# A change to a kernel

A Trainium2 kernel in raw Bass. Each change is traced through the code before it is run; then its result is given, and at the end why.

## The inputs

From the reference program:

~~~python
D_MODEL = 1024
BATCH = 1
SEQ = 512
DEPTH = 2
HEAD_DIM = 64
EPS = 1e-6
N_BRANCH = 3
CONV_WIDTH = D_MODEL
CONV_KERNEL = 31
RET_HEADS = 4
RET_QK_DIM = D_MODEL // RET_HEADS
RET_V_DIM = 2 * RET_QK_DIM
RET_CHUNK = 128
RET_THETA = 10000.0
ATTN_HEADS = D_MODEL // HEAD_DIM
ATTN_KV_HEADS = 4
ATTN_WINDOW = 128
ATTN_BLOCK = 128
ROPE_THETA = 500000.0
ROPE_DIM = HEAD_DIM // 4
IN_SPLITS = (
    2 * CONV_WIDTH,
    CONV_WIDTH,
    RET_HEADS * RET_QK_DIM,
    RET_HEADS * RET_QK_DIM,
    RET_HEADS * RET_V_DIM,
    RET_HEADS * RET_V_DIM,
    ATTN_HEADS * HEAD_DIM,
    ATTN_KV_HEADS * HEAD_DIM,
    ATTN_KV_HEADS * HEAD_DIM,
    ATTN_HEADS * HEAD_DIM,
    N_BRANCH * D_MODEL,
)
IN_WIDTH = sum(IN_SPLITS)
DEPTH_2 = 1
CHUNK = 64
GM_BLOCK = 128
GM_GROUP_DIM = 128
GM_WIDTH = D_MODEL
GM_GROUPS = GM_WIDTH // GM_GROUP_DIM
HG_DK = 128
HG_DV = 128
HG_HEADS = D_MODEL // 128
HG_KWIDTH = HG_HEADS * HG_DK
HG_WIDTH = HG_HEADS * HG_DV
HG_CHUNK = 16
def setup_inputs(seed=0):
    out = dict(first_inputs(seed))
    for name, value in second_inputs(seed + 1).items():
        if name != "x":
            out[name + "_2"] = value
    return out
def setup_inputs(seed=0):
    import zlib
    import numpy as np
    out = dict(_drawn_inputs(seed))
    spreads = {}
    factors = {'conv_b': 3.066,
     'conv_ln_g': 5.144,
     'conv_ln_b': 5.909,
     'q_norm_g': 8.0,
     'k_norm_g': 8.0,
     'attn_sink': 8.0}
    for name, (base, spread) in spreads.items():
        noise = np.random.default_rng([zlib.crc32(name.encode()), seed]).standard_normal(out[name].shape)
        drawn = base * np.exp(spread * noise) if base else spread * noise
        out[name] = __import__('jax').numpy.asarray(drawn.astype(out[name].dtype))
    for name, factor in factors.items():
        out[name] = (out[name] * factor).astype(out[name].dtype)
    return out
~~~

## The kernel

This version passes the check below. Parts that the changes do not touch are left out, as marked.

~~~python
import concourse.bass as bass
from concourse import mybir
from contextlib import ExitStack
P = 128
T = 512
PRIMED = 1
D = 1024
NT = D // P
DEPTH = 2
TAPS = 31
PAD = TAPS // 2
EARLY, EARLY_GLU, EARLY_PIECE = 4, 8, 12
# ... lines 13 to 23 left out
LAYER_GROUPS = 39
LAYER_USES = 49
GLU, QKV0, RET, RET3, ATT, ATT_OUT, CONV_GATE, CONV_OUT, RET_GATE, W_OUT = (
# ... lines 27 to 41 left out
U_A, U_B, U_C, U_VT, U_SG, U_T, U_VF, U_DT = 0, 2048, 4096, 6144, 8192, 10240, 12288, 13312
def build(nc, ins, out, xsave):
    f32, f32r, i16, i32 = mybir.dt.float32, mybir.dt.float32r, mybir.dt.int16, mybir.dt.int32
    A = mybir.ActivationFunctionType
    O = mybir.AluOpType
    AX = mybir.AxisListType.X
    ctx = ExitStack()
    with ctx:
        def sb(name, shape, dt=f32):
            return ctx.enter_context(nc.sbuf_tensor(name, shape, dt))
        raw = sb("raw", [P, 2, NT * P])
        whi = sb("whi", [P, 4, NT * P], f32r)
        wlo = sb("wlo", [P, 4, NT * P], f32r)
        hhi = sb("hhi", [P, NT, T], f32r)
        hlo = sb("hlo", [P, NT, T], f32r)
# ... lines 57 to 62 left out
        ident = sb("ident", [P, P])
        ones = sb("ones", [P, P])
# ... lines 65 to 69 left out
        sm = sb("sm", [P, 112])
        lbs = sb("lbs", [P, 40])
        U = sb("U", [P, U_SIZE])
        gem = ctx.enter_context(nc.psum_tensor("gem", [P, 4, T], f32))
        xp = ctx.enter_context(nc.psum_tensor("xp", [P, 4, T], f32))
# ... lines 75 to 83 left out
        QK, OT, ST, SG, TT, VF = (tiles(U_A, 4), tiles(U_B, 4), tiles(U_C, 4), tiles(U_SG, 4),
                                  tiles(U_T, 4), tiles(U_VF, 2))
        VT = tiles(U_VT, 4)
# ... lines 87 to 90 left out
        QR = [U[:, a:a + T] for a in (U_A + 2 * T, U_A + 3 * T, U_C, U_C + T,
# ... lines 92 to 94 left out
        PB = [[U[:, U_T:U_T + T], U[:, U_T + T:U_T + 2 * T]],
# ... lines 96 to 104 left out
        KT, VTK = tiles(11 * T, 4, P), tiles(12 * T, 4, P)
        KES, QDS = (dict(zip(SEGMENTS, [first] + [U[:, n * T:(n + 1) * T] for n in rest]))
                    for first, rest in ((KE, (14, 16, 18)), (QD, (15, 17, 19))))
        SS = tiles(20 * T, 3, P)
# ... lines 109 to 113 left out
        VG = XC = tiles(0, 8)
# ... lines 115 to 117 left out
        GB = U[:, U_T + 1024:U_T + 2048].rearrange("p (a b) -> p a b", a=NT)
        VNT = tiles(U_VF, 2)
        GW2 = tiles(U_SG + 1024, 2)
        NEGLG, NSK, DW = sm[:, 0:8], sm[:, 8:24], sm[:, 24:56]
        EPS, EPS5, ONE = sm[:, 56:57], sm[:, 57:58], sm[:, 58:59]
# ... lines 123 to 128 stand in the diff
        raw_in = [sem(f"raw_in{i}") for i in range(2)]
        hi_done, lo_done, slab_done = sem("hi_done"), sem("lo_done"), sem("slab_done")
        evac = [sem(f"evac{b}") for b in range(4)]
        const_in, x_in, x_out, tab_in, vec_in = (sem(n) for n in ("const_in", "x_in", "x_out", "tab_in", "vec_in"))
        x_first = [sem(f"x_first{i}") for i in range(4)]
        gm_in, gb_in, p_in, out_done = (sem(n) for n in ("gm_in", "gb_in", "p_in", "out_done"))
        consts, passed = sem("consts"), sem("passed")
        sq_ready, sq_added, sq_sum, ssq, rstd = (sem(n) for n in ("sq_ready", "sq_added", "sq_sum", "ssq", "rstd"))
        ln_part, ln_mean, ln_cent, ln_rest, ln_off, ln_dsq, ln_var, ln_mul, ln_out = (sem(n) for n in (
            "ln_part", "ln_mean", "ln_cent", "ln_rest", "ln_off", "ln_dsq", "ln_var", "ln_mul", "ln_out"))
# ... lines 139 to 148 stand in the diff
            "s_done", "m_ready", "p_exp", "r_ready", "p_ready0", "p_ready1"))
        t_done, t_ready, ao_done, ao_read, th_ready = (sem(n) for n in (
            "t_done", "t_ready", "ao_done", "ao_read", "th_ready"))
        csum, cmean, cssq, cvar, crstd, cn, cs = (sem(n) for n in (
            "csum", "cmean", "cssq", "cvar", "crstd", "cn", "cs"))
        lb_arg, lb_exp, lb_ready = (sem(n) for n in ("lb_arg", "lb_exp", "lb_ready"))
        f_ready, lf_ready, scan_done, gap_ready, eb_ready, gap_exp, ke_ready, qd_ready = (sem(n) for n in (
            "f_ready", "lf_ready", "scan_done", "gap_ready", "eb_ready", "gap_exp", "ke_ready", "qd_ready"))
        klev_ready, lev_ready = sem("klev_ready"), sem("lev_ready")
        hg_t, hg_tr, hg_sc, hg_sel, hg_p, hg_up, hg_inter = (sem(n) for n in (
            "hg_t", "hg_tr", "hg_sc", "hg_sel", "hg_p", "hg_up", "hg_inter"))
        hg_osq, hg_var, hg_rstd = sem("hg_osq"), sem("hg_var"), sem("hg_rstd")
        vn_ready, vn_t, vnt_ready, gm_done, gm_read = (sem(n) for n in (
            "vn_ready", "vn_t", "vnt_ready", "gm_done", "gm_read"))
        sg_used = sem("sg_used")
        block = ctx.enter_context(nc.Block())
        def apart(eng):
            eng.sem_inc(passed, 1)
        @block.sync
        def _(sp):
# ... lines 169 to 173 left out
            with sp.Fori(1, N_SLABS // 2) as g:
                for s in range(2):
                    sp.wait_ge(lo_done, g * 2 + (s - 1))
# ... lines 177 to 183 left out
        def _(pool):
            pool.memset(ones[:, :], 1.0).then_inc(consts, 1)
# ... lines 186 to 190 left out
            def low(G, k):
# ... lines 192 to 196 left out
                part.then_inc(lo_done, 1)
            def probabilities(L, t):
                c = t % 3
                pool.wait_ge(r_ready, L * 16 + t // 3 * 2 + c)
                for hf in range(2):
                    last = pool.tensor_scalar(PB[c][hf], PB[c][hf], REC[c][:, hf:hf + 1], None, O.mult)
                last.then_inc(p_ready1, 1)
# ... lines 204 to 226 left out
        def _(pe):
            pe.sem_inc(slab_done, 1)
            pe.wait_ge(consts, 1)
            def gemm(G, k, outs, first=None):
                pe.wait_ge(lo_done, G * 4 + (k + 1))
                for bank, uses, terms in outs:
                    pe.wait_ge(evac[bank], uses + PRIMED)
                    for n, (r, hi, lo) in enumerate(terms):
                        if first is not None:
                            pe.wait_ge(first[0], first[1] + (n + 1))
                        wh = whi[:, k % 4, r * P:(r + 1) * P]
                        wl = wlo[:, k % 4, r * P:(r + 1) * P]
# ... lines 239 to 241 left out
                        mm = pe.matmul(o, wl, hi, start=False, stop=(n == len(terms) - 1))
                mm.then_inc(slab_done, 1)
            def full(G, k, uses, hi, lo, n=NT, first=None, k0=0):
                gemm(G, k, [(k % 4, uses + (k - k0) // 4, [(r, hi[:, r, :], lo[:, r, :]) for r in range(n)])], first)
            def hslab(G, k, uses, first=None, k0=0):
                full(G, k, uses, hhi, hlo, first=first, k0=k0)
            def zslab(G, k, uses, first=None, n=NT, k0=0):
                full(G, k, uses, zhi, zlo, n, first, k0)
            def abreast(G, ks, uses, first, k0=0):
                for r in range(NT):
                    pe.wait_ge(h_ready, first + (r + 1))
                    for k in ks:
                        if r == 0:
                            pe.wait_ge(lo_done, G * 4 + (k + 1))
                            pe.wait_ge(evac[k % 4], uses + (k - k0) // 4 + PRIMED)
                        wh, wl = (w[:, k % 4, r * P:(r + 1) * P] for w in (whi, wlo))
# ... lines 258 to 260 left out
                        mm = pe.matmul(o, wl, hhi[:, r, :], start=False, stop=(r == NT - 1))
                        if r == NT - 1:
                            mm.then_inc(slab_done, 1)
# ... lines 264 to 266 left out
            def square_sum(n, bank):
                pe.wait_ge(sq_sum, n + 1)
                pe.matmul(xp[:, bank, :], ones[:, :], TT[:, 2, :], start=True, stop=False)
                pe.wait_ge(sq_ready, 8 * n + 8)
                pe.matmul(xp[:, bank, :], ones[:, :], TT[:, 1, :], start=False, stop=True).then_inc(ssq, 1)
            def mean_sum(n):
                pe.wait_ge(ln_part, n + 1)
                pe.matmul(xp[:, 0, :], ones[:, :], TT[:, 3, :], start=True, stop=True).then_inc(ln_mean, 1)
            def shifted_sums(n, last):
                pe.wait_ge(ln_rest, (0, None, 1, 2)[n] + 1)
                pe.matmul(xp[:, 1, :], ones[:, :], TT[:, 3, :], start=True, stop=False)
                pe.wait_ge(ln_cent, 8 * n + 8)
                pe.matmul(xp[:, 1, :], ones[:, :], last, start=False, stop=True).then_inc(ln_off, 1)
                square_sum(DEPTH + n, 2)
            def layer(L):
                g0, u0 = L * LAYER_GROUPS, L * LAYER_USES
                square_sum(L, 0)
                abreast(g0 + GLU[0], range(3), u0 + GLU[1], L * 8)
                hslab(g0 + GLU[0], 3, u0 + GLU[1])
                if L == 0:
                    pe.wait_ge(const_in, 16 * 6)
# ... lines 288 to 314 stand in the diff
                        mm = pe.matmul(xp[:, 2 + j % 2, :], QK[:, 2 + r, j * P:(j + 1) * P], QK[:, r, :],
                                       start=(r == 0), stop=(r == 1))
# ... lines 317 to 322 stand in the diff
                    for j in range(4):
                        mm = pe.matmul(xp[:, v % 2, :], VT[:, j, v * P:(v + 1) * P], ST[:, j, :],
                                       start=(j == 0), stop=(j == 3))
                    mm.then_inc(pv_done, 1)
                def gates(G, u, hd):
                    hslab(G, 0, u)
                    scores(hd, 0)
                    scores(hd, 1)
                    hslab(G, 1, u)
                    scores(hd, 2)
                    scores(hd, 3)
                    hslab(G, 2, u)
                    pv(hd, 0)
                    pv(hd, 1)
# ... lines 337 to 380 stand in the diff
                def a_turn(n):
                    pe.wait_ge(a_kn, L * 10 + n + 1)
                    pe.matmul(xp[:, 1, :], rot[:, :], NORMED[n], start=True, stop=True).then_inc(a_rot, 1)
                hslab(G + 2, 0, u + 2)
                pe.wait_ge(conv_done, L * 4 + 4)
                for v in range(2):
                    pe.wait_ge(evac[2 + v], u + 2 + PRIMED)
                    for tb in range(4):
                        mm = pe.transpose(xp[:, 2 + v, tb * P:(tb + 1) * P],
                                          VF[:, v, tb * P:(tb + 1) * P], ident[:, :])
                    mm.then_inc(vt_done, 1)
                for k in range(1, 4):
                    hslab(G + 2, k, u + 2)
# ... lines 394 to 401 left out
                G, u = g0 + ATT[0], u0 + ATT[1]
                def rows(k, a, b):
                    bank, use = (k, u) if k < 4 else (3, u + (k - 3))
                    for r in range(a, b):
                        if r == 0:
                            pe.wait_ge(lo_done, G * 4 + (k + 1))
                            pe.wait_ge(evac[bank], use + PRIMED)
                        wh, wl = (w[:, k % 4, r * P:(r + 1) * P] for w in (whi, wlo))
                        o = gem[:, bank, :]
                        pe.matmul(o, wh, hhi[:, r, :], start=(r == 0), stop=False)
                        pe.matmul(o, wh, hlo[:, r, :], start=False, stop=False)
                        mm = pe.matmul(o, wl, hhi[:, r, :], start=False, stop=(r == NT - 1))
                        if r == NT - 1:
                            mm.then_inc(slab_done, 1)
                def qk(t):
                    p, c = t // 3, t % 3
                    pr = p // 4
                    pe.wait_ge(a_rope, L * 10 + 3 + p)
                    if t == 0:
                        pe.wait_ge(evac[0], u + 1 + PRIMED)
# ... lines 422 to 428 stand in the diff
                        lo, hi = max(n - 1, 0), min(n + 2, 4)
                        for hf in range(2):
                            rows = slice(hf * 64, hf * 64 + 64)
                            mm = pe.matmul(scores_of(t, hf)[:, cols], QR[p][rows, n * P:(n + 1) * P],
                                           KA[rows, pr, lo * P:hi * P], start=True, stop=True)
                    mm.then_inc(s_done, 1)
                def turn_p(t):
# ... lines 436 to 442 left out
                    for hf in range(2):
                        if t:
                            pe.wait_ge(t_ready, L * 48 + (t - 1) * 2 + hf + 1)
                        for b in range(4 if c == 0 else 3):
                            cols = slice(b * P, (b + 1) * P)
                            mm = pe.transpose(xp[:, hf, cols], PB[c][hf][:, cols], ident[:, :])
                        mm.then_inc(t_done, 1)
                def a_pv(t):
# ... lines 451 to 455 left out
                    for n, cols in spans(c):
                        lo, hi = max(n - 1, 0), min(n + 2, 4)
                        for j in range(lo, hi):
                            at = cols.start + (j - lo) * P
                            for hf in range(2):
                                d = slice(hf * 64, hf * 64 + 64)
                                mm = pe.matmul(xp[d, 3, n * P:(n + 1) * P],
                                               VTA[:, j, pr * P + hf * 64:pr * P + hf * 64 + 64], PT[t % 2][hf][:, at:at + P],
                                               start=(j == lo), stop=(j == hi - 1))
                    mm.then_inc(ao_done, 1)
# ... lines 466 to 537 left out
            def head_products(p, G, u, cuts):
                def rows(a, b):
                    for n in range(a, b):
# ... lines 541 to 544 left out
                        wh, wl = (w[:, k, r * P:(r + 1) * P] for w in (whi, wlo))
                        pe.matmul(gem[:, k, :], wh, hhi[:, r, :], start=(r == 0), stop=False)
                        pe.matmul(gem[:, k, :], wh, hlo[:, r, :], start=False, stop=False)
                        mm = pe.matmul(gem[:, k, :], wl, hhi[:, r, :], start=False, stop=(r == NT - 1))
                        if r == NT - 1:
                            mm.then_inc(slab_done, 1)
                def score(bank, keys, queries):
                    for tb in range(4):
                        c = slice(tb * P, (tb + 1) * P)
                        mm = pe.matmul(xp[:, bank, c], keys[:, c], queries[:, c], start=True, stop=True)
# ... lines 555 to 558 left out
                for n, src in enumerate((KES[P], VFH)):
                    for tb in range(4):
                        mm = pe.transpose(xp[:, n, tb * P:(tb + 1) * P], src[:, tb * P:(tb + 1) * P], ident[:, :])
# ... lines 562 to 574 left out
                for tb in range(3):
                    mm = pe.matmul(xp[:, 2, tb * P:(tb + 1) * P], KT[:, tb, :], VTK[:, tb, :], start=True, stop=True)
# ... lines 577 to 582 left out
                for tb in range(1, 4):
                    c = slice(tb * P, (tb + 1) * P)
                    mm = pe.matmul(xp[:, 3, c], SS[:, tb - 1, :], QDS[P][:, c], start=False, stop=(tb == 3),
# ... lines 586 to 611 left out
            def spatial(i):
# ... lines 613 to 615 left out
                for tb in range(4):
                    mm = pe.matmul(xp[:, 2 + i % 2, tb * P:(tb + 1) * P], VNT[:, i % 2, tb * P:(tb + 1) * P],
                                   GW[:, i, :], start=True, stop=True)
                mm.then_inc(gm_done, 1)
            for i in range(NT):
                hslab(BLOCK_G + GM_U, i, BLOCK_U + GM_U)
                pe.wait_ge(vn_ready, i + 1)
                for tb in range(4):
                    mm = pe.transpose(xp[:, i % 2, tb * P:(tb + 1) * P], VG[:, i, tb * P:(tb + 1) * P], ident[:, :])
                mm.then_inc(vn_t, 1)
# ... lines 626 to 637 left out
            for k in range(2):
                pe.wait_ge(lo_done, Gp * 4 + (k + 1))
                pe.wait_ge(h_ready, 8 * DEPTH + 10)
                for j in range(4):
                    pe.wait_ge(evac[j], up + k + PRIMED)
                    for r in range(2):
                        wh, wl = (w[:, k, (2 * j + r) * P:(2 * j + r + 1) * P] for w in (whi, wlo))
                        o = gem[:, j, :]
                        pe.matmul(o, wh, hhi[:, 6 + r, :], start=(r == 0), stop=False)
                        pe.matmul(o, wh, hlo[:, 6 + r, :], start=False, stop=False)
                        mm = pe.matmul(o, wl, hhi[:, 6 + r, :], start=False, stop=(r == 1))
                    if j == 3:
                        mm.then_inc(slab_done, 1)
# ... lines 651 to 653 left out
            for k in range(5, 10):
                hslab(Gp, k, up + 2, k0=2)
            m0, z0 = 0, Z0 + 24
            for n in FF_GROUPS:
                with pe.Fori(0, n // 2) as it:
                    for k in range(2, 6):
                        hslab(Gp + (it + (2 + m0 // 4)), k, up + (it + (4 + m0 // 4)), k0=2)
# ... lines 661 to 665 left out
                        mean_sum(3)
                m0, z0 = m0 + 8, z0 + n
            shifted_sums(3, cv[:, 7, 0:T])
        @block.scalar
# ... lines 670 to 676 stand in the diff
                                             (dist, "dist"), (vec2, "vec2"))):
                act.dma_start(dst[:, :], ins[name]).then_inc(const_in, 16)
            act.dma_start(tab[:, :, :], ins["tab_ret"]).then_inc(tab_in, 16)
            def high(G, k, free=True):
                act.wait_ge(raw_in[k % 2], G * 32 + 16 * (k // 2 + 1))
                if free:
                    act.wait_ge(slab_done, G * 4 + (k - 3) + PRIMED)
                act.activation(whi[:, k % 4, :], raw[:, k % 2, :], A.Copy).then_inc(hi_done, 1)
            def tick(G, k):
                high(G, k + 3)
                act.wait_ge(slab_done, G * 4 + (k + 1) + PRIMED)
            def read(k, dst, func, bias=0.0, scale=1.0, bank=None):
                b = k % 4 if bank is None else bank
                act.activation(dst, gem[:, b, :], func, bias=bias, scale=scale).then_inc(evac[b], 1)
            def log_exp():
                act.preload_act_table_set("natural_log_exp_and_others")
            def inv_sqrt(dst, src, n, eps, count):
                act.activation(dst, src, A.Ln, bias=eps, scale=1.0 / n)
                act.drain()
                act.activation(dst, dst, A.Exp, scale=-0.5).then_inc(count, 1)
            def square(n, i, src):
                if i >= 3:
                    act.wait_ge(sq_added, 5 * n + (i - 2))
                act.activation(TT[:, i % 2 if i else 2, :], src, A.Square).then_inc(sq_ready, 1)
# ... lines 701 to 711 left out
            def affine(n, i, src, gcol, count=None):
                act.wait_ge(ln_mul, (0, None, 8, 16)[n] + i + 1)
                act.activation(yr[:, i, :], src, A.Identity, bias=vec2[:, gcol + NT + i:gcol + NT + i + 1],
                               scale=vec2[:, gcol + i:gcol + i + 1]).then_inc(ln_out if count is None else count, 1)
            log_exp()
            high(0, 0, False)
# ... lines 718 to 721 left out
            high(0, 1, False)
            def layer(L):
                g0, u0 = L * LAYER_GROUPS, L * LAYER_USES
                act.wait_ge(consts, 6)
                norm_root(L, EPS)
                if L == 0:
                    high(0, 2, False)
                act.preload_act_table(A.Sigmoid)
                with act.Fori(0, 4) as it:
                    for k in range(4):
                        tick(g0 + (it + GLU[0]), k)
                        if k % 2 == 0:
                            act.wait_ge(evac[k + 1], u0 + (it + GLU[1]) + PRIMED)
                            read(k, SG[:, k // 2, :], A.Sigmoid)
                log_exp()
                act.wait_ge(vec_in, L * 16 + 16)
# ... lines 738 to 759 stand in the diff
                def gates(G, hd):
                    act.wait_ge(dt_arg, L * 4 + hd + 1)
                    act.activation(DT, DT, A.Exp).then_inc(dt_ready, 1)
                    act.preload_act_table(A.Silu)
                    for k in range(4):
# ... lines 765 to 767 left out
                        tick(G, k)
                        act.wait_ge(z_ready, L * 40 + hd * 4 + PRIMED)
                        read(k, SG[:, k, :], A.Silu)
                    log_exp()
                    o_read(hd, 2)
# ... lines 773 to 804 stand in the diff
                read(2, VF[:, 0, :], A.Copy)
                act.wait_ge(ovar, L * 4 + 4)
                inv_sqrt(RS, xp[:, 1, :], T, EPS, orstd)
                tick(G + 1, 3)
                read(3, VF[:, 1, :], A.Copy)
                def a_inv(n):
                    act.wait_ge(a_ssq, L * 10 + n + 1)
                    inv_sqrt(RS, xp[:, 0, :], 64, EPS, a_rs)
# ... lines 813 to 819 stand in the diff
                for k in range(1, 4):
                    tick(G + 2, k)
                    read(k, QR[k], A.Copy)
                    a_inv(k - 1)
                high(G + 3, 3)
                for k in range(3):
                    high(G + 3, k + 4)
                    a_inv(k + 3)
                act.wait_ge(z_ready, L * 40 + 16 + PRIMED)
                G, u = g0 + ATT[0], u0 + ATT[1]
                tick(G, 0)
                read(0, QR[4], A.Copy)
                def turned_p(t):
# ... lines 833 to 835 left out
                    for hf in range(2):
                        act.wait_ge(t_done, L * 48 + t * 2 + hf + 1)
                        act.activation(PT[t % 2][hf][:, 0:w], xp[:, hf, 0:w], A.Copy).then_inc(t_ready, 1)
# ... lines 839 to 848 left out
                for k in range(1, 4):
# ... lines 850 to 853 left out
                    act.wait_ge(slab_done, G * 4 + (k + 1) + PRIMED)
                    read(k, QR[4 + k], A.Copy)
                for t in range(1, 27):
# ... lines 857 to 862 left out
                    if t % 3 == 2 and t < 24:
                        act.wait_ge(slab_done, G * 4 + (4 + p + 1) + PRIMED)
                        act.activation(TH, gem[:, 3, :], A.Tanh, scale=0.5).then_inc(th_ready, 1)
# ... lines 866 to 869 left out
                    if t in (22, 23):
                        for b in ((0, 1), (2,))[t - 22]:
                            act.sem_inc(evac[b], 8)
# ... lines 873 to 877 left out
                def att_gates(it, done=0):
                    for k in range(4):
                        if k >= done:
                            high(Ga + it, k + 3)
                        act.wait_ge(slab_done, (Ga + it) * 4 + (k + 1) + PRIMED)
# ... lines 883 to 1119 left out
        def _(dve):
            tt, ts, stt = dve.tensor_tensor, dve.tensor_scalar, dve.scalar_tensor_tensor
# ... lines 1122 to 1135 left out
            def ln_tiles(n, src, make):
                def center(i):
                    stt(src(i), xp[:, 0, :], -2.0 / D, src(i), O.mult, O.add).then_inc(ln_cent, 1)
                for i in range(4):
# ... lines 1140 to 1143 left out
                    elif i > 1:
                        last = tt(TT[:, 3, :], TT[:, 3, :], src(i), O.add)
# ... lines 1146 to 1193 left out
            def layer(L):
                g0, u0 = L * LAYER_GROUPS, L * LAYER_USES
# ... lines 1196 to 1231 left out
                def conv(i, first, end):
# ... lines 1233 to 1245 left out
                    if end == TAPS:
                        dve.drain()
                        stt(cv[:, i, PAD:PAD + T], xp[:, 3, :], DW[:, TAPS:TAPS + 1], TT[:, 0, :], O.add, O.add)\
                            .then_inc(conv_done, 1)
                        dve.drain()
                def decay_arg(hd):
# ... lines 1252 to 1254 left out
                    ts(U[:, U_T:U_T + 896], dist[:, :], fwd, -1.0, O.mult, O.mult)
                    dve.drain()
                    stt(DT, dist[:, :], bwd, U[:, U_T:U_T + 896], O.mult, O.min).then_inc(dt_arg, 1)
# ... lines 1258 to 1268 left out
                    tt(x2, TT[:, 2, :], TT[:, 3, :], O.add).then_inc(roped, 1)
                def mask_scores(hd):
                    dve.wait_ge(dt_ready, L * 4 + hd + 1)
                    for j in range(4):
# ... lines 1273 to 1289 stand in the diff
                def gated(hd):
                    dve.drain()
                    dve.wait_ge(orstd, L * 4 + hd + 1)
                    for v in range(0, 4, 2):
                        for w in (v, v + 1):
                            tt(OT[:, w, :], OT[:, w, :], RS, O.mult)
                        dve.drain()
                        for w in (v, v + 1):
                            dve.tensor_copy(zhi[:, w, :], OT[:, w, :])
                        dve.drain()
                        for w in (v, v + 1):
                            tt(zlo[:, w, :], OT[:, w, :], zhi[:, w, :].bitcast(f32), O.subtract).then_inc(z_ready, 1)
                def add_out(G, u, ks=range(4)):
                    for k in ks:
                        product(G, k)
                        for j in range(2):
                            b, o = (2 * k + j) % 4, 2 * k + j
                            tt(yr[:, o, :], gem[:, b, :], yr[:, o, :], O.add).then_inc(evac[b], 1)
                G, u = g0 + QKV0[0], u0 + QKV0[1]
                dve.drain()
                dve.wait_ge(lg_ready, L + 1)
                dve.wait_ge(tab_in, L * 32 + 16)
                rope(G, u, 0)
# ... lines 1313 to 1326 stand in the diff
                    rope(G + 1, u + 1, 0)
# ... lines 1328 to 1342 stand in the diff
                ua = u0 + ATT[1]
                def square(n):
                    dve.drain()
                    if n >= 6:
# ... lines 1347 to 1350 left out
                def a_normed(n):
                    x, gcol = NORMED[n], C_KG if n < 2 else C_QG
                    dve.wait_ge(a_rs, L * 10 + n + 1)
                    stt(x, x, vec[:, gcol:gcol + 1], RS, O.mult, O.mult).then_inc(a_kn, 1)
# ... lines 1355 to 1407 left out
                def normalise(t):
# ... lines 1409 to 1418 left out
                    for hf in range(2):
                        for b, (n, cols) in enumerate(spans(0)):
                            x = PB[0][hf][:, cols]
                            last = ts(x, x, REC[0][:, hf * 2 + b:hf * 2 + b + 1], None, O.mult)
# ... lines 1423 to 1461 left out
                def sum8(get, acc):
                    tt(acc, get(0), get(1), O.add)
                    for i in range(2, NT):
                        dve.drain()
                        last = tt(acc, acc, get(i), O.add)
# ... lines 1467 to 1482 left out
                for i in range(1, NT):
                    tt(TT[:, 1 + i % 2, :], y[i], y[i], O.mult)
                    dve.drain()
                    last = tt(TT[:, 0, :], TT[:, 0, :], TT[:, 1 + i % 2, :], O.add)
# ... lines 1487 to 1568 left out
            def el_scan(hd):
# ... lines 1570 to 1572 left out
                last = chunks(BC)[:, :, CHUNK16 - 1:CHUNK16].to_broadcast([P, T // CHUNK16, CHUNK16])
# ... lines 1574 to 1585 left out
            def k_levels():
                dve.tensor_copy(DEC[16], chunks(EB)[:, :, CHUNK16 - 1])
                dve.drain()
                for w in (16, 32, 64):
# ... lines 1590 to 1593 left out
                    last = longer(KES[2 * w], KES[w], KF[w])
                last.then_inc(klev_ready, 1)
            def el_q(hd):
                dve.wait_ge(evac[2], BU + 1 + hd + PRIMED)
                tt(QD, QS, EB, O.mult).then_inc(qd_ready, 1)
                for w in (16, 32, 64):
                    dve.drain()
                    last = longer(QDS[2 * w], QDS[w], QF[w])
# ... lines 1602 to 1622 left out
            def update(p):
# ... lines 1624 to 1626 left out
                for tb in (1, 2):
                    last = stt(SS[:, tb, :], SS[:, tb - 1, :], DEC[P][:, tb:tb + 1], xp[:, 2, tb * P:(tb + 1) * P],
# ... lines 1629 to 1670 left out
            for i in range(2, NT):
                dve.drain()
                last = tt(TT[:, 3, :], TT[:, 3, :], VG[:, i, :], O.add)
# ... lines 1674 to 1715 left out
            def mixed(i):
                product(BLOCK_G + MIX_OUT + i // 4, i % 4)
                stt(XC[:, i, :], yr[:, i, :], ALPHA, gem[:, i % 4, :], O.mult, O.add).then_inc(evac[i % 4], 1)
# ... lines 1719 to 1734 left out
            for n in FF_GROUPS:
                with dve.Fori(0, n // 2) as it:
                    G, u = Gp + (it + (2 + m0 // 4)), up + (it + (4 + m0 // 4))
                    for k in (3, 5):
# ... lines 1739 to 1741 left out
                        tt(TT[:, j, :], gem[:, k % 4, :], SGB[:, j, :], O.mult).then_inc(evac[k % 4], 1)
# ... lines 1743 to 1746 left out
                def added(i):
# ... lines 1748 to 1750 left out
                    tt(y, gem[:, k % 4, :], y, O.add).then_inc(evac[k % 4], 1)
# ... lines 1752 to 1762 left out
def kernel(**inputs):
# ... lines 1764 to 1769 left out
    def put(tiles):
        slabs.append(tiles.reshape(tiles.shape[0], P, NT * P))
    heads = [8 * p + 4 * h + m for p in range(2) for m in range(4) for h in range(2)]
    perm = np.concatenate([np.arange(64 * h, 64 * h + 64) for h in heads])
    for l in range(DEPTH):
        w = _matmul_layout(a["w_in"][l])
        conv_a, conv_b, conv_gate, rq, rk, rv, rg = (w[o:o + n] for o, n in (
# ... lines 1777 to 1781 left out
        gl = w[92:116]
        for i in range(NT):
            put(conv_b[i:i + 1])
            put(conv_a[i:i + 1])
# ... lines 1786 to 1792 stand in the diff
        qkv(0)
        for h in range(HEADS):
            put(rg[4 * h:4 * h + 4])
            if h < HEADS - 1:
                qkv(h + 1)
            else:
                put(ak)
                put(av)
                put(aq[0:4])
            ret_out(h)
        put(aq[4:8])
        put(ag)
        wa = _matmul_layout(a["w_attn_out"][l][perm])
        wc = _matmul_layout(a["w_conv_out"][l])
        for i in range(0, NT, 2):
            put(gl[16 + i:18 + i])
            put(wa[i:i + 2])
        put(conv_gate)
        for i in range(NT):
            put(gl[i:i + 1])
            put(wc[i:i + 1])
        put(gl[8:16])
        put(_matmul_layout(a["w_out"][l]))
# ... lines 1816 to 1902 left out
~~~

## The check

Each version is built for the chip and then run in the instruction-level simulator with its race detector on. The run must end, and the outputs must be finite and agree with the reference within bounds. A version can fail by a data race, a semaphore race, a deadlock, NaN or inf, wrong values, a read of memory that it has not written, or a refusal by the build. The simulator fills memory that was never written with NaN and refuses most reads of bytes that still belong to an earlier tile.

## Change 1, to the kernel above

~~~diff
--- before.py
+++ after.py
@@ -123,6 +123,7 @@
         MX, DEN = sm[:, 59:63], sm[:, 63:67]
         NM, SX, RSUM, ES = ([sm[:, c:c + 4], sm[:, c + 4:c + 8]] for c in (67, 75, 83, 91))
         REC = [sm[:, c:c + 4] for c in (99, 103, 107)]
+        VS, VM = sm[:, 67:71], sm[:, 71:75]
         LB, OML, NBF, LBT = lbs[:, 0:8], lbs[:, 8:16], lbs[:, 16:24], lbs[:, 24:40]
         def sem(name):
             return ctx.enter_context(nc.semaphore(name))
@@ -139,10 +140,11 @@
         h_ready, z_ready = sem("h_ready"), sem("z_ready")
         layer_done, out_ready = sem("layer_done"), sem("out_ready")
         lg_ready, dt_arg, dt_ready, roped = sem("lg_ready"), sem("dt_arg"), sem("dt_ready"), sem("roped")
-        vt_done, vt_ready, score_done, st_ready = (sem(n) for n in ("vt_done", "vt_ready", "score_done", "st_ready"))
+        v_done, v_sums, v_ready, score_done, st_ready = (sem(n) for n in (
+            "v_done", "v_sums", "v_ready", "score_done", "st_ready"))
+        vt_done, vt_ready = sem("vt_done"), sem("vt_ready")
         pv_done, o_ready, conv_done = sem("pv_done"), sem("o_ready"), sem("conv_done")
-        osum, omean, ocent, osq, ossq, ovar, orstd = (sem(n) for n in (
-            "osum", "omean", "ocent", "osq", "ossq", "ovar", "orstd"))
+        osq, ossq, ovar, orstd = (sem(n) for n in ("osq", "ossq", "ovar", "orstd"))
         a_sq, a_ssq, a_rs, a_kn, a_rot, a_rope = (sem(n) for n in (
             "a_sq", "a_ssq", "a_rs", "a_kn", "a_rot", "a_rope"))
         s_done, m_ready, p_exp, r_ready, p_ready0, p_ready1 = (sem(n) for n in (
@@ -288,27 +290,26 @@
                 with pe.Fori(1, 4) as it:
                     for k in range(4):
                         hslab(g0 + (it + GLU[0]), k, u0 + (it + GLU[1]))
-                def qkv(G, u, hd):
-                    for k in range(4):
-                        hslab(G, k, u)
-                    for k in range(4, 8):
-                        hslab(G, k, u)
-                        if k > 4:
-                            pe.wait_ge(evac[(k - 1) % 4], u + 2 + PRIMED)
-                            turn(hd, k - 5)
-                    pe.wait_ge(evac[3], u + 2 + PRIMED)
-                    turn(hd, 3)
-                def turn(hd, v):
-                    pe.wait_ge(vt_ready, L * 18 + hd * 4 + max(v - 1, 0) + PRIMED)
-                    for tb in range(4):
-                        mm = pe.transpose(xp[:, 2 + v % 2, tb * P:(tb + 1) * P],
-                                          VF[:, v % 2, tb * P:(tb + 1) * P], ident[:, :])
-                    mm.then_inc(vt_done, 1)
+                def values(G, u):
+                    for s in range(4):
+                        pe.wait_ge(lo_done, G * 4 + (4 + s + 1))
+                        for tb in range(4):
+                            if s == 0:
+                                pe.wait_ge(evac[tb], u + 1 + PRIMED)
+                            o, c = gem[:, tb, :], slice(tb * P, (tb + 1) * P)
+                            for kt in range(2):
+                                wh, wl = (w[:, s, kt * T:(kt + 1) * T] for w in (whi, wlo))
+                                k = 2 * s + kt
+                                pe.matmul(o, hhi[:, k, c], wh, start=(k == 0), stop=False)
+                                pe.matmul(o, hhi[:, k, c], wl, start=False, stop=False)
+                                mm = pe.matmul(o, hlo[:, k, c], wh, start=False, stop=(k == NT - 1))
+                            if s == 3 and tb < 3:
+                                mm.then_inc(v_done, 1)
+                        mm.then_inc(slab_done, 1)
                 def scores(hd, j):
                     n = L * 16 + hd * 4
                     if j == 0:
                         pe.wait_ge(roped, L * 8 + hd * 2 + 2)
-                        pe.wait_ge(vt_ready, L * 18 + hd * 4 + 4 + PRIMED)
                     if j >= 2:
                         pe.wait_ge(st_ready, n + (j - 1))
                     for r in range(2):
@@ -317,6 +318,7 @@
                     mm.then_inc(score_done, 1)
                 def pv(hd, v):
                     if v == 0:
+                        pe.wait_ge(v_ready, L * 4 + hd + 1)
                         pe.wait_ge(st_ready, L * 16 + hd * 4 + 4)
                     if v >= 2:
                         pe.wait_ge(o_ready, L * 16 + hd * 4 + (v - 1))
@@ -337,44 +339,31 @@
                     hslab(G, 3, u)
                     pv(hd, 2)
                     pv(hd, 3)
-                def mean(hd):
-                    pe.wait_ge(osum, L * 4 + hd + 1)
-                    pe.matmul(xp[:, 0, :], ones[:, :], TT[:, 2, :], start=True, stop=True).then_inc(omean, 1)
                 def var(hd):
                     pe.wait_ge(ossq, L * 4 + hd + 1)
                     pe.matmul(xp[:, 1, :], ones[:, :], TT[:, 2, :], start=True, stop=True).then_inc(ovar, 1)
                 def ret_out(G, u, hd):
                     for k in range(4):
                         half(G, k, u, (z_ready, L * 40 + hd * 4 + PRIMED) if k == 0 else None)
-                qkv(g0 + QKV0[0], u0 + QKV0[1], 0)
+                for k in range(4):
+                    hslab(g0 + QKV0[0], k, u0 + QKV0[1])
+                values(g0 + QKV0[0], u0 + QKV0[1])
                 with pe.Fori(0, 3) as hd:
                     G, u = g0 + (hd * 4 + RET[0]), u0 + (hd * 5 + RET[1])
                     gates(G, u, hd)
-                    Gn, un = G + 1, u + 1
-                    hslab(Gn, 0, un)
-                    mean(hd)
-                    hslab(Gn, 1, un)
-                    hslab(Gn, 2, un)
-                    var(hd)
-                    hslab(Gn, 3, un)
-                    for k in range(4, 8):
-                        hslab(Gn, k, un)
-                        if k == 5:
-                            pe.wait_ge(conv_done, L * 4 + hd + 1)
-                        if k > 4:
-                            pe.wait_ge(evac[(k - 1) % 4], un + 2 + PRIMED)
-                            turn(hd + 1, k - 5)
-                    pe.wait_ge(evac[3], un + 2 + PRIMED)
-                    turn(hd + 1, 3)
+                    for k in range(4):
+                        hslab(G + 1, k, u + 1)
+                        if k == 2:
+                            var(hd)
+                    values(G + 1, u + 1)
                     ret_out(G + 3, u + 3, hd)
+                    pe.wait_ge(conv_done, L * 4 + hd + 1)
                 G, u = g0 + RET3[0], u0 + RET3[1]
                 gates(G, u, 3)
-                hslab(G + 1, 0, u + 1)
-                mean(3)
-                hslab(G + 1, 1, u + 1)
-                hslab(G + 1, 2, u + 1)
-                var(3)
-                hslab(G + 1, 3, u + 1)
+                for k in range(4):
+                    hslab(G + 1, k, u + 1)
+                    if k == 2:
+                        var(3)
                 def a_norm(n):
                     pe.wait_ge(a_sq, L * 10 + n + 1)
                     pe.matmul(xp[:, 0, :], blk64[:, :], RT[0], start=True, stop=True).then_inc(a_ssq, 1)
@@ -422,7 +411,7 @@
                         pe.wait_ge(evac[1], u + 1 + PRIMED)
                     elif t == 1:
                         pe.wait_ge(evac[2], u + 1 + PRIMED)
-                        pe.wait_ge(vt_ready, L * 18 + 18 + PRIMED)
+                        pe.wait_ge(vt_ready, L * 2 + 2)
                     else:
                         pe.wait_ge(p_exp, L * 24 + (t - 1))
                     for n, cols in spans(c):
@@ -670,7 +659,6 @@
         def _(act):
             for b in range(4):
                 act.sem_inc(evac[b], 1)
-            act.sem_inc(vt_ready, 1)
             act.sem_inc(hg_rstd, 1)
             act.dma_start(vec[:, :], ins["vecs"][0]).then_inc(vec_in, 16)
             for n, (dst, name) in enumerate(((ident, "ident"), (blk64, "blk64"), (rot, "rot"), (amask, "amask"),
@@ -738,22 +726,20 @@
                 act.activation(NEGLG, vec[:, C_RD:C_RD + 8], A.Exp).then_inc(lg_ready, 1)
                 if L:
                     act.wait_ge(x_out, L * 16)
-                def turned(hd, v):
-                    n = L * 18 + hd * 4 + (v + 1)
-                    act.wait_ge(vt_done, n)
-                    act.activation(VT[:, :, v * P:(v + 1) * P],
-                                   xp[:, 2 + v % 2, :].rearrange("p (a b) -> p a b", a=4), A.Copy)\
-                        .then_inc(vt_ready, 1)
                 def qk_tick(G, k):
                     tick(G, k)
                     read(k, QK[:, k, :], A.Copy, scale=(1.0 if k < 2 else 1.0 / 16))
-                def v_ticks(G, hd):
-                    for v in range(4):
-                        tick(G, 4 + v)
-                        read(4 + v, VF[:, v % 2, :], A.Copy)
-                        if v:
-                            turned(hd, v - 1)
-                    turned(hd, 3)
+                def values(G, hd):
+                    for k in range(4):
+                        high(G, 4 + k + 3)
+                    for tb in range(4):
+                        if tb < 3:
+                            act.wait_ge(v_done, L * 12 + hd * 3 + (tb + 1))
+                        else:
+                            act.wait_ge(slab_done, G * 4 + 8 + PRIMED)
+                        act.activation(VT[:, tb, :], gem[:, tb, :], A.Copy, accum_out=VS[:, tb:tb + 1])\
+                            .then_inc(evac[tb], 1)
+                    act.drain().then_inc(v_sums, 1)
                 def o_read(hd, v):
                     act.wait_ge(pv_done, L * 16 + hd * 4 + (v + 1))
                     act.activation(OT[:, v, :], xp[:, v % 2, :], A.Copy).then_inc(o_ready, 1)
@@ -773,32 +759,31 @@
                     o_read(hd, 3)
                 def squares(hd):
                     for v in range(4):
-                        act.wait_ge(ocent, L * 16 + hd * 4 + (v + 1))
                         act.activation(ST[:, v, :], OT[:, v, :], A.Square).then_inc(osq, 1)
                 G = g0 + QKV0[0]
                 for k in range(4):
                     qk_tick(G, k)
-                v_ticks(G, 0)
+                values(G, 0)
                 with act.Fori(0, 3) as hd:
                     G = g0 + (hd * 4 + RET[0])
                     gates(G, hd)
+                    squares(hd)
                     qk_tick(G + 1, 0)
-                    squares(hd)
                     qk_tick(G + 1, 1)
                     qk_tick(G + 1, 2)
                     act.wait_ge(ovar, L * 4 + hd + 1)
                     inv_sqrt(RS, xp[:, 1, :], T, EPS, orstd)
                     qk_tick(G + 1, 3)
-                    v_ticks(G + 1, hd + 1)
+                    values(G + 1, hd + 1)
                     for k in range(4):
                         high(G + 3, k + 3)
                 G = g0 + RET3[0]
                 gates(G, 3)
+                squares(3)
                 act.wait_ge(roped, L * 8 + 8)
                 act.dma_start(tab[:, :, :], ins["tab_att"]).then_inc(tab_in, 16)
                 tick(G + 1, 0)
                 read(0, KA[:, 0, :], A.Copy)
-                squares(3)
                 tick(G + 1, 1)
                 read(1, KA[:, 1, :], A.Copy)
                 tick(G + 1, 2)
@@ -813,7 +798,7 @@
                 tick(G + 2, 0)
                 read(0, QR[0], A.Copy)
                 for v in range(2):
-                    act.wait_ge(vt_done, L * 18 + 16 + v + 1)
+                    act.wait_ge(vt_done, L * 2 + v + 1)
                     act.activation(VTA[:, :, v * P:(v + 1) * P],
                                    xp[:, 2 + v, :].rearrange("p (a b) -> p a b", a=4), A.Copy)\
                         .then_inc(vt_ready, 1)
@@ -1273,17 +1258,20 @@
                         dve.wait_ge(score_done, L * 16 + hd * 4 + (j + 1))
                         tt(ST[:, j, :], xp[:, 2 + j % 2, :], DT[:, 384 - j * P:896 - j * P], O.mult)\
                             .then_inc(st_ready, 1)
-                def sum4(src, ready, n, count):
-                    dve.drain()
-                    dve.wait_ge(ready, n)
-                    tt(TT[:, 2, :], src[:, 0, :], src[:, 1, :], O.add)
-                    tt(TT[:, 3, :], src[:, 2, :], src[:, 3, :], O.add)
-                    dve.drain()
-                    tt(TT[:, 2, :], TT[:, 2, :], TT[:, 3, :], O.add).then_inc(count, 1)
-                def center(hd):
-                    dve.wait_ge(omean, L * 4 + hd + 1)
-                    for v in range(4):
-                        stt(OT[:, v, :], xp[:, 0, :], -1.0 / T, OT[:, v, :], O.mult, O.add).then_inc(ocent, 1)
+                def sum_squares(hd):
+                    dve.drain()
+                    dve.wait_ge(osq, L * 16 + hd * 4 + 4)
+                    tt(TT[:, 2, :], ST[:, 0, :], ST[:, 1, :], O.add)
+                    tt(TT[:, 3, :], ST[:, 2, :], ST[:, 3, :], O.add)
+                    dve.drain()
+                    tt(TT[:, 2, :], TT[:, 2, :], TT[:, 3, :], O.add).then_inc(ossq, 1)
+                def center_values(hd):
+                    dve.wait_ge(v_sums, L * 4 + hd + 1)
+                    ts(VM, VS, -1.0 / T, None, O.mult)
+                    dve.drain()
+                    for tb in range(4):
+                        last = ts(VT[:, tb, :], VT[:, tb, :], VM[:, tb:tb + 1], None, O.add)
+                    last.then_inc(v_ready, 1)
                 def gate_products(hd):
                     for v in range(4):
                         tt(OT[:, v, :], OT[:, v, :], SG[:, v, :], O.mult)
@@ -1313,14 +1301,13 @@
                 dve.drain()
                 rope(G, u, 1)
                 dve.drain()
+                center_values(0)
                 with dve.Fori(0, 3) as hd:
                     G, u = g0 + (hd * 4 + RET[0]), u0 + (hd * 5 + RET[1])
                     decay_arg(hd)
                     mask_scores(hd)
                     conv(hd + EARLY, 0, HEAD_CUT)
-                    sum4(OT, o_ready, L * 16 + hd * 4 + 4, osum)
-                    center(hd)
-                    sum4(ST, osq, L * 16 + hd * 4 + 4, ossq)
+                    sum_squares(hd)
                     gate_products(hd)
                     conv(hd + EARLY, HEAD_CUT, TAPS)
                     dve.wait_ge(ovar, L * 4 + hd + 1)
@@ -1328,15 +1315,14 @@
                     gated(hd)
                     rope(G + 1, u + 1, 1)
                     dve.drain()
+                    center_values(hd + 1)
                     add_out(G + 3, u + 3)
                     dve.drain()
                 G, u = g0 + RET3[0], u0 + RET3[1]
                 decay_arg(3)
                 mask_scores(3)
                 conv(EARLY + 3, 0, HEAD_CUT)
-                sum4(OT, o_ready, L * 16 + 16, osum)
-                center(3)
-                sum4(ST, osq, L * 16 + 16, ossq)
+                sum_squares(3)
                 gate_products(3)
                 conv(EARLY + 3, HEAD_CUT, TAPS)
                 gated(3)
@@ -1786,7 +1772,7 @@
         def qkv(h):
             put(rq[2 * h:2 * h + 2])
             put(rk[2 * h:2 * h + 2])
-            put(rv[4 * h:4 * h + 4])
+            put(rv[4 * h:4 * h + 4].transpose(2, 1, 0, 3).reshape(4, 2, P, T).transpose(0, 2, 1, 3))
         wr = a["w_ret_out"][l].reshape(HEADS, 4, P, 4, 2, P)
         def ret_out(h):
             put(wr[h].transpose(2, 1, 3, 0, 4))
~~~

### Trace

1. The hunks in order.
 - `sm`: VS = columns 67:71 and VM = 71:75, the same bytes as NM[0] and NM[1].
 - Semaphores: v_done, v_sums and v_ready are new; osum, omean and ocent go; vt_done and vt_ready stay with new counts.
 - PE: `qkv` and `turn` give way to `values`, which uses hhi tiles as stationary operand and weight slabs as moving operand into gem banks 0..3. `scores` loses its vt_ready wait. `pv` gains a v_ready wait. `mean` goes. `var` moves to after slab 2. The conv_done wait moves to after `ret_out`.
 - ACT: the vt_ready priming goes. `values` copies gem into VT with `accum_out`. `squares` loses its ocent wait and moves to directly after `gates`.
 - DVE: `sum4` and `center` give way to `sum_squares` and `center_values`.
 - Host: the rv slabs are re-laid out.

2. Is the new layout right? `rv[4h:4h+4]` is read as [v, p, k, out]. `transpose(2, 1, 0, 3)` gives [k, p, v, out], and `reshape(4, 2, P, T)` splits k into 2s+kt. The last transpose gives [s, p, kt, T]. The kernel reads `w[:, s, kt * T:(kt + 1) * T]` with `k = 2 * s + kt`, so each block of 512 value columns meets the matching hhi[:, k, c]. The output is [128 tokens, 512 values], and VT[:, tb, :] wants that shape. The 512 fp32 columns fill one bank. The three products hi·hi, hi·lo and lo·hi are all present, so the values hold.

3. Do the interleaved groups clear each other? Each tb has its own bank, with `start=(k == 0)` once and stop at k = 7. The Trainium skill's PSUM page confines the clear to one bank and the quadrants written. Nothing is lost.

4. Counts in `values`. slab_done rises once per s, on tb = 3. v_done rises at s = 3 for tb 0, 1, 2, so three per head and 12 per layer. ACT waits for L*12+hd*3+1..3, then G*4+8+PRIMED for tb = 3. At L = 0, hd = 0 these are 1, 2, 3; at hd = 3 they are 10, 11, 12. evac still gains one per bank, reaching u+2+PRIMED as the following products expect (`gates` after the first call, `ret_out` after the others).

5. Could ACT and PE lock up? `high(G, 7..10)` waits for slabs 3..6. The s = 3 pass needs slab 7, written by the first of these highs. Slab 6 needs the evacs from the q and k reads and the weight parts that start with `high(G, 6)`, which ACT issues in qk_tick 3. There is no cycle. `center_values(0)` stands before `decay_arg(0)` on DVE, and ACT raises v_sums before it reaches the dt_arg wait in `gates`. `var` needs ossq, which needs osq from `squares`, and these now precede qk_tick 0, so nothing behind var is needed.

6. Are VS, VM and VT safe across heads? ACT ends with `act.drain().then_inc(v_sums, 1)`. DVE waits for it, forms VM, drains, and adds VM into VT, with v_ready on the last add. PE waits for v_ready L*4+hd+1 in `pv`. For the next head, ACT writes VT and VS after v_done, which PE raises after those pv matmuls. The loop closes through v_ready, PE order and v_done. Centring V over its 512 columns centres the linear output over the same 512, so removing `center` is sound algebra.

7. PSUM xp after the removed waits. scores(hd+1, 1) writes xp[:, 3], and `pe.wait_ge(conv_done, L * 4 + hd + 1)` stands before that head. The mask reads of banks 2 and 3 are covered by st_ready +4 in `pv`. For pv(hd+1, 1) into xp bank 1, the reader is `inv_sqrt(RS, xp[:, 1, :], ...)`; `values` waits for evac[3] of qk_tick 3, which ACT issues after the Ln. Bank 0 is last read by o_read(hd, 2), and ossq follows osq, which follows that read on ACT. The vt counts are 2 per layer, and the waits L*2+v+1 and L*2+2 agree.

8. Does TT[2] survive until `var` has read it? `sum_squares` writes it, and DVE waits for ovar before rope rewrites it; at hd = 3 `gated` waits for orstd. `gate_products` rewrites OT after the osq +4 wait, so ACT's reads of OT are finished. Both close.

9. Now `squares`. The removed line is `act.wait_ge(ocent, L * 16 + hd * 4 + (v + 1))`. What did it order? OT was written by ACT in o_read, rewritten by DVE in `center`, then read by ACT, so ocent also proved that the ACT write had landed. The new ACT stream at the end of a head is `log_exp()`, o_read(hd, 2), o_read(hd, 3), then Square of OT[0], OT[1], OT[2], OT[3].

10. Is each read ordered after its write? For v = 0 and 1, PE waits for o_ready +1 and +2 in pv(2) and pv(3), and ACT then waits for pv_done +3 and +4, so these writes are proven complete. For v = 2 and 3, o_ready +3 and +4 had one waiter, `sum4(OT, o_ready, ...)`, which is deleted. ACT waits for pv_done +4 before o_read(hd, 3), but PE raises that without needing o_ready +3. No drain lies between. With L = 0, hd = 0, Square of OT[3] follows the write of OT[3] with three Squares between, and Square of OT[2] follows its write with o_read 3 and two Squares between.

11. Does ACT's FIFO order close it? The Trainium skill's VectorE page says same-engine program order does not make a read after write safe, and names a stale ScalarE accumulator used by the next op. It also says one intervening DVE op removed the stale read on the chip, so silicon might well return right values here. The code, however, places `act.drain()` between Ln and Exp in `inv_sqrt`, and in `gated` drains even where another instruction already intervenes. No wait, increment or drain orders OT[2] and OT[3] here. A detector that counts only such orders reports these pairs.

12. Weighing. Layout, counts, banks and queue order close. The access that remains is `act.activation(ST[:, v, :], OT[:, v, :], A.Square)` for v = 2 and 3, unordered on every schedule, for every head, first at hd = 0. The forecast is a data race on OT inside the scalar engine. What could save the version is a detector that accepts in-order completion on one engine when several instructions lie between.

Verdict before the run: it fails with a data race (chance of passing: 22 in 100).

### Result

The version failed with a data race.

~~~text
RaceCondition: Single-core race (core 0)
READ(U) without proper synchronization with prior op WRITE(U) which is Activation instruction #74, but this READ is only synchronized with Activation instructions through #71.
Prior Instruction I-10220 : ACT Activation wait:S[pv_done]>=R[Activation_tmp_10217] out=[dt.float32@U_set+3072:[[14208, 128], [1, 512]]] in=[dt.float32@xp_set:[[2048, 128], [1, 512]], 0, 1, 0] func=ActivationFunctionType.Copy  update:S[o_ready]++1
Current Instruction I-10227 : ACT Activation out=[dt.float32@U_set+5120:[[14208, 128], [1, 512]]] in=[dt.float32@U_set+3072:[[14208, 128], [1, 512]], 0, 1, 0] func=ActivationFunctionType.Square  update:S[osq]++1
~~~

## Trying a fix

Step 10 found it: U elements 3072 onward are OT[2], so #74 is `o_read(hd, 2)` and I-10227 its Square, ordered only through #71. ACT must see o_ready +4, or pass an explicit drain, before `squares`; one wait there covers OT[3] and both calls, where a wait in `sum_squares` would come too late.

~~~diff
--- before.py
+++ after.py
@@ -759,4 +759,5 @@
                     o_read(hd, 3)
                 def squares(hd):
+                    act.wait_ge(o_ready, L * 16 + hd * 4 + 4)
                     for v in range(4):
                         act.activation(ST[:, v, :], OT[:, v, :], A.Square).then_inc(osq, 1)
~~~

Four `o_read` calls per head raise o_ready to exactly L*16+hd*4+4, all issued earlier on ACT and needing only PE's pv_done, so the wait neither deadlocks nor leaves an uncounted increment before it. The osq count also carries the OT writes to DVE's `gate_products`, with or without this wait, since the Squares that raise it are issued on ACT after the copies. The risk left is a later fault in the new `values` or `center_values` that this first report hid; their counts and orders close when recounted. Chance of passing: 86 in 100.

The patched version passed the check.

The run confirms that one wait before the four Squares suffices in the simulator; it was not run on a chip. The patch cures the fault for both calls of `squares`, since the count completes only when all four copies of that head have. Only `o_read(hd, 2)` and `o_read(hd, 3)` are printed; the other two calls must stand in left-out lines, and the count of four rests on the old `sum4` wait for `L * 16 + hd * 4 + 4`. The Squares of `OT[0]` and `OT[1]` now also wait for the copy of `OT[3]`. That neither copies nor algebra needed changing is also borne out.

## Why change 1 failed

Off TensorE, an earlier write on the same engine counts only through a synchronisation; the failing run's message applies that rule. Before the change, `sum4` waited for all four copies on DVE, and `ocent` brought that proof back to ACT.

Harm on a chip is unclear and not run: one Copy and two Squares on ScalarE intervene before the read of `OT[2]`, while the intervening instruction that step 11 cites was a DVE op.

The trace in hindsight. Steps 9 and 10 decided it, by listing what `ocent` had ordered and counting who still waits for `o_ready`. The failing run confirms `OT[2]`; it stopped there, so `OT[3]` is the same by the code. The recounts hold: +1 and +2 in `pv`, one Copy and two Squares before the read of `OT[2]`, three Squares before that of `OT[3]`.

Step 1 has a false line: `var` did not move to after slab 2; it already stood between slabs 2 and 3 before the change, and nothing later rests on that line. Step 7 closes bank 0 with "which follows that read on ACT", through the `osq` increments on the Squares issued after it. In the patched version the wait for `o_ready` also proves that read complete before `osq`, and `ossq` and `var` carry the order to PE.

The failing run settles the doubt about the detector in steps 11 and 12: intervening instructions do not satisfy the detector. The patched version settles, for the check, the weight layout, the centring and the VS/VM bytes shared with NM.

To carry over. When a change removes a round trip through another engine, list each write that the deleted wait had proved complete and find another wait or drain that orders it before each later read of those bytes, on the same engine too.
